# Move the low-part splits of up-projection tiles 8 to 87 from GpSimd to the Vector engine, interleaved with expert retrieval, and re-pace the prefetch of the next layer's modulation

A Trainium2 kernel in raw Bass, reviewed for correctness before it was run.

## The reference

~~~python
import jax, jax.numpy as jnp
from jax import lax
import numpy as np
D_MODEL = 1024
BATCH = 1
SEQ = 512
DEPTH = 2
CHUNK = 64
D_MIX = D_MODEL
D_CONV = D_MIX // 2
D_POOL = D_MIX - D_CONV
CONV_HEADS = 8
CONV_WIDTH = 31
POOL_WINDOWS = (2, 4, 8, 16)
N_POOL_GROUPS = len(POOL_WINDOWS)
POOL_GROUP = D_POOL // N_POOL_GROUPS
D_IN = 2 * D_CONV + D_POOL
PEER_HEADS = 8
N_KEYS = 128
N_EXPERTS = N_KEYS * N_KEYS
D_KEY = 256
D_HALF = D_KEY // 2
PEER_TOPK = 16
PEER_BLOCK = 128
EPS = 1e-6
kernel_name = "hybrid_conv_pool_peer_encoder"
def rmsnorm(x, g):
    xf = x.astype(jnp.float32)
    y = xf * lax.rsqrt(jnp.mean(xf * xf, axis=-1, keepdims=True) + EPS)
    return (y * g.astype(jnp.float32)).astype(x.dtype)
def modulate(h, shift, scale):
    return h * (1 + scale[:, None, :]) + shift[:, None, :]
def conv_mixer(z_val, z_gate, w_dw, b_dw, ln_g, ln_b):
    u = z_val * jax.nn.sigmoid(z_gate)
    y = lax.conv_general_dilated(
        u, w_dw[:, None, :], window_strides=(1,),
        padding=[(CONV_WIDTH - 1, 0)],
        dimension_numbers=("NWC", "WIO", "NWC"),
        feature_group_count=D_CONV) + b_dw
    yf = y.astype(jnp.float32)
    mu = jnp.mean(yf, axis=-1, keepdims=True)
    var = jnp.mean(jnp.square(yf - mu), axis=-1, keepdims=True)
    yn = (yf - mu) * lax.rsqrt(var + EPS) * ln_g.astype(jnp.float32) + ln_b.astype(jnp.float32)
    return jax.nn.silu(yn).astype(z_val.dtype)
def pool_mixer(z, w_grp, b_grp, scale):
    B, S, _ = z.shape
    zf = z.astype(jnp.float32)
    cs = jnp.cumsum(zf, axis=1)
    t1 = jnp.arange(1, S + 1, dtype=jnp.float32)[None, :, None]
    outs = []
    for g, w in enumerate(POOL_WINDOWS):
        sl = slice(g * POOL_GROUP, (g + 1) * POOL_GROUP)
        csg = cs[:, :, sl]
        lagged = jnp.pad(csg, ((0, 0), (w, 0), (0, 0)))[:, :S]
        cnt = jnp.minimum(t1, float(w))
        outs.append((csg - lagged) / cnt - zf[:, :, sl])
    p = jnp.concatenate(outs, axis=-1).astype(z.dtype).reshape(B, S, N_POOL_GROUPS, POOL_GROUP)
    y = jnp.einsum("bsgc,gcd->bsgd", p, w_grp) + b_grp
    return y.reshape(B, S, D_POOL) * scale
def peer(h, w_q, sub_keys, u_tab, v_tab):
    B, S, D = h.shape
    T = B * S
    hf = h.reshape(T, D)
    q = (hf @ w_q).reshape(T, PEER_HEADS, 2, D_HALF)
    s = jnp.einsum("thpd,hpkd->thpk", q, sub_keys).astype(jnp.float32)
    top_v, top_i = lax.top_k(s, PEER_TOPK)
    comb = (top_v[:, :, 0, :, None] + top_v[:, :, 1, None, :]).reshape(
        T, PEER_HEADS, PEER_TOPK * PEER_TOPK)
    best_v, best_j = lax.top_k(comb, PEER_TOPK)
    i1 = jnp.take_along_axis(top_i[:, :, 0], best_j // PEER_TOPK, axis=-1)
    i2 = jnp.take_along_axis(top_i[:, :, 1], best_j % PEER_TOPK, axis=-1)
    idx = (i1 * N_KEYS + i2).astype(jnp.int32)
    gate = jax.nn.softmax(best_v, axis=-1).astype(h.dtype)
    M = PEER_HEADS * PEER_TOPK
    nb = T // PEER_BLOCK
    xs = hf.reshape(nb, PEER_BLOCK, D)
    ids = idx.reshape(nb, PEER_BLOCK, M)
    gs = gate.reshape(nb, PEER_BLOCK, M)
    def block(args):
        xb, ib, gb = args
        a = jnp.einsum("tmd,td->tm", u_tab[ib], xb)
        wgt = gb * jax.nn.gelu(a, approximate=False)
        return jnp.einsum("tm,tmd->td", wgt, v_tab[ib])
    y = lax.map(block, (xs, ids, gs))
    return y.reshape(B, S, D)
def setup_inputs(seed: int = 0) -> dict:
    key = jax.random.key(seed)
    ks = jax.random.split(key, 24)
    f32 = jnp.float32
    D = D_MODEL
    def nrm(k, shape, scale):
        return jax.random.normal(k, shape, f32) * scale
    return {
        "x": nrm(ks[0], (BATCH, SEQ, D), 1.0),
        "c": nrm(ks[1], (BATCH, D), 1.0),
        "w_ada": nrm(ks[2], (DEPTH, D, 6 * D), 0.5 * D ** -0.5),
        "b_ada": nrm(ks[3], (DEPTH, 6 * D), 0.02),
        "norm1_g": 1.0 + nrm(ks[4], (DEPTH, D), 0.05),
        "norm2_g": 1.0 + nrm(ks[5], (DEPTH, D), 0.05),
        "w_in": nrm(ks[6], (DEPTH, D, D_IN), D ** -0.5),
        "w_out": nrm(ks[7], (DEPTH, D_MIX, D), D_MIX ** -0.5),
        "conv_w": nrm(ks[8], (DEPTH, CONV_WIDTH, D_CONV), CONV_WIDTH ** -0.5),
        "conv_b": nrm(ks[9], (DEPTH, D_CONV), 0.02),
        "conv_ln_g": 1.0 + nrm(ks[10], (DEPTH, D_CONV), 0.05),
        "conv_ln_b": nrm(ks[11], (DEPTH, D_CONV), 0.02),
        "pool_w": nrm(ks[12], (DEPTH, N_POOL_GROUPS, POOL_GROUP, POOL_GROUP), POOL_GROUP ** -0.5),
        "pool_b": nrm(ks[13], (DEPTH, N_POOL_GROUPS, POOL_GROUP), 0.02),
        "pool_scale": 1.0 + nrm(ks[14], (DEPTH, D_POOL), 0.1),
        "peer_wq": nrm(ks[15], (DEPTH, D, PEER_HEADS * D_KEY), D ** -0.5),
        "peer_keys": nrm(ks[16], (DEPTH, PEER_HEADS, 2, N_KEYS, D_HALF), D_HALF ** -0.5),
        "peer_u": nrm(ks[17], (DEPTH, N_EXPERTS, D), D ** -0.5),
        "peer_v": nrm(ks[18], (DEPTH, N_EXPERTS, D), (PEER_HEADS * PEER_TOPK) ** -0.5),
        "final_g": 1.0 + nrm(ks[19], (D,), 0.05),
    }
def reference(x, c, w_ada, b_ada, norm1_g, norm2_g, w_in, w_out, conv_w, conv_b,
              conv_ln_g, conv_ln_b, pool_w, pool_b, pool_scale, peer_wq, peer_keys,
              peer_u, peer_v, final_g):
    cond = jax.nn.silu(c)
    for l in range(DEPTH):
        mod = cond @ w_ada[l] + b_ada[l]
        sh1, sc1, g1, sh2, sc2, g2 = jnp.split(mod, 6, axis=-1)
        h = modulate(rmsnorm(x, norm1_g[l]), sh1, sc1)
        z = h @ w_in[l]
        ya = conv_mixer(z[..., :D_CONV], z[..., D_CONV:2 * D_CONV],
                        conv_w[l], conv_b[l], conv_ln_g[l], conv_ln_b[l])
        yb = pool_mixer(z[..., 2 * D_CONV:], pool_w[l], pool_b[l], pool_scale[l])
        mix = jnp.concatenate([ya, yb], axis=-1) @ w_out[l]
        x = x + g1[:, None, :] * mix
        h = modulate(rmsnorm(x, norm2_g[l]), sh2, sc2)
        x = x + g2[:, None, :] * peer(h, peer_wq[l], peer_keys[l], peer_u[l], peer_v[l])
    return rmsnorm(x, final_g)
_drawn_inputs = setup_inputs
def setup_inputs(seed=0):
    import zlib
    import numpy as np
    out = dict(_drawn_inputs(seed))
    spreads = {}
    factors = {'norm1_g': 3.355,
     'norm2_g': 8.0,
     'conv_b': 8.0,
     'conv_ln_g': 5.498,
     'conv_ln_b': 8.0,
     'pool_b': 8.0,
     'peer_wq': 2.858,
     'peer_keys': 2.828,
     'peer_u': 3.158,
     'peer_v': 2.842}
    for name, (base, spread) in spreads.items():
        noise = np.random.default_rng([zlib.crc32(name.encode()), seed]).standard_normal(out[name].shape)
        drawn = base * np.exp(spread * noise) if base else spread * noise
        out[name] = __import__('jax').numpy.asarray(drawn.astype(out[name].dtype))
    for name, factor in factors.items():
        out[name] = (out[name] * factor).astype(out[name].dtype)
    return out
~~~

## The kernel before

This version passed the check below.

Parts that the change does not touch are left out, as marked.

~~~python
import itertools
from contextlib import ExitStack
import concourse.bass as bass
from concourse import mybir
ALU = mybir.AluOpType
ACT = mybir.ActivationFunctionType
AX_X = mybir.AxisListType.X
F32 = mybir.dt.float32
F32R = mybir.dt.float32r
F16 = mybir.dt.float16
U32 = mybir.dt.uint32
I32 = mybir.dt.int32
P = 128
LOWEST = -3.4028234e38
GATE_UP = 16384.0
COL_NORM1, COL_NORM2, COL_BADA = 0, 8, 16
COL_CONVB, COL_LNG, COL_LNB, COL_POOLB, COL_POOLS, COL_CONVW = 64, 68, 72, 76, 80, 84
def hybrid_encoder(nc, x_in, c_in, ada_t, win_t, wout_t, wq_t, u_t, v_t, keys_in, poolw_in, small_in,
                   finalg_in, ident_in, out):
    DEPTH, N_ADA = ada_t.shape[0], ada_t.shape[1]
    D = ada_t.shape[3]
    KC = D // P
    LAST = DEPTH - 1
    T = x_in.shape[2]
    N_WIN, N_WOUT, N_WQ, N_U, N_V = (w.shape[1] for w in (win_t, wout_t, wq_t, u_t, v_t))
    CONV = N_WIN // 3
    TAPS = 31
    WINDOWS = (2, 4, 8, 16)
    HEADS, TOPK = N_WQ // 2, 16
    SEGS = 2 * HEADS
    TT = T // P
    EPS = 1e-6
    RING = 4
    SHARED = 4
    PE_TAPS = TAPS + SHARED
    OWN_LOW = N_WIN + 2
    SUM_LAG = 3
    ADDED = 5
    TAPS_PER_LOW = 6
    GATED_AT = {18: 1, 34: 2, 50: 3}
    BEGUN = 2
    EARLY_LATER = 4
    LATER_SLOTS = 4
    UPAD, ZPAD = TAPS - 1, max(WINDOWS)
    stages, base = {}, 0
    for name, n in (("win", N_WIN), ("wout", N_WOUT), ("wq", N_WQ), ("u", N_U), ("f", N_U + N_V)):
        assert n % RING == 0
        stages[name] = base
        base += n
    CHUNKS = base
    ROUNDS = stages["f"] // RING
    RINGS = 2 * RING
    TURNS_RING = (N_U + N_V) // RINGS
    NEXT_SLOTS = 8
    NEXT_FROM, PER_ROUND = 5, 4
    OWN_ADA = KC
    N_NEXT = OWN_ADA + N_ADA
    NEXT_ROUNDS = (N_NEXT - NEXT_SLOTS) // PER_ROUND
    ADA_FIRST = 2 * KC
    LATER = N_ADA - ADA_FIRST - OWN_ADA
    ADA_EARLY = 2
    RETRIEVING = 20 * N_U // 32
    DENSE = T // 2
    SPARSE = T - DENSE
    PICKS = HEADS * TOPK
    TURNS = SPARSE // P * PICKS
    FOUR = 4
    ROWS = 16
    TOK = 8
    GTOK = 64
    GBLOCKS = DENSE // GTOK
    EARLY, LATE = RETRIEVING + 2 * RING, DENSE // TOK
    STEP = 8
    BLOCKS = N_U // STEP
    FIRST_ADDS = (0, 0, 2, 2, 3, 3, 3, 3)
    FIRST_AT = tuple(itertools.accumulate(FIRST_ADDS, initial=0))
    CELLS_AHEAD = 12
    WEIGHED = 2 + TURNS // FOUR
    assert N_U == N_V and TURNS == ROWS * BLOCKS and ROWS == 2 * STEP == sum(FIRST_ADDS) and SPARSE == 2 * P
    ROWS_PER_CHUNK = ROWS // (N_U - EARLY - LATE)
    assert ROWS == ROWS_PER_CHUNK * (N_U - EARLY - LATE)
    GCH = GTOK // TOK
    PER_BANK = 512 // P
    SIDE = 2
    WIDE, NARROW, ROWS_WIDE = 16, 4, 3
    CANDS = ROWS_WIDE * WIDE + (TOPK - ROWS_WIDE) * NARROW
    ga_dram = nc.dram_tensor("ga_scratch", [N_U, P, SPARSE], F32, kind="Internal").ap()
    g_dram = nc.dram_tensor("g_scratch", [GBLOCKS, P, N_U, GTOK], F32, kind="Internal").ap()
    ctx = ExitStack()
    with ctx:
        def sb(name, shape, dt=F32):
            return ctx.enter_context(nc.sbuf_tensor(name, shape, dt))
        def sem(name):
            return ctx.enter_context(nc.semaphore(name))
# ... lines 95 to 97 left out
        h_lo = sb("h_lo", [P, KC, T], F32R)
        ring = sb("ring", [P, RING, KC * P])
        w_hi = sb("w_hi", [P, 2, KC * P], F32R)
        w_lo = sb("w_lo", [P, 2, KC * P], F32R)
        v_hi = sb("v_hi", [P, 2, T], F32R)
        v_lo = sb("v_lo", [P, 2, T], F32R)
# ... lines 104 to 106 left out
        z_pad = sb("z_pad", [P, CONV, ZPAD + T])
        keys = sb("keys", [P, SEGS * P])
        small = sb("small", [P, COL_CONVW + CONV * TAPS])
        ones = sb("ones", [P, P])
# ... lines 111 to 174 left out
        bank = ctx.enter_context(nc.psum_tensor("bank", [P, 8, 512], F32))
# ... lines 176 to 221 left out
        ROOTS = 3
# ... lines 223 to 226 left out
        def wait_lo(eng, l, first, n):
            eng.wait_ge(tile_used[n % RING], ROUNDS * l + first + (n // RING) + 2)
        def wait_fused_landed(eng, l, q, n):
            eng.wait_ge(fused_landed[n % RINGS], 16 * TURNS_RING * l + 32 * q + (16 * (n // RINGS) + 16))
# ... lines 231 to 242 left out
        def _(sp):
            sp.dma_start(x[:, :, :], x_in).then_inc(x_landed, 16)
            sp.dma_start(cond[:, :], c_in.to_broadcast([P, D])).then_inc(cond_landed, 16)
            sp.dma_start(finalg[:, :], finalg_in).then_inc(const_landed, 16)
            sp.dma_start(ident[:, :], ident_in).then_inc(const_landed, 16)
# ... lines 248 to 251 left out
            def load_tile(l, src, i, first, n):
                sp.wait_ge(tile_used[n % RING], ROUNDS * l + first + (n // RING + 1))
                sp.dma_start(ring[:, n % RING, :], src[l, i]).then_inc(tile_landed[n % RING], 16)
            def load_later(n):
                sp.wait_ge(later_used[n % LATER_SLOTS], n // LATER_SLOTS + 1)
                sp.dma_start(later(n), ada_t[0, ADA_FIRST + n]).then_inc(later_landed[n % LATER_SLOTS], 16)
            with sp.Fori(0, DEPTH) as l:
# ... lines 259 to 287 left out
                def load_next(turn, s):
                    sp.wait_ge(next_used[s], N_NEXT // NEXT_SLOTS * l + turn + 1)
                    sp.dma_start(ada_next[:, s, :], ada_t[(l + 1) % DEPTH, NEXT_SLOTS * (turn - 1) + s])\
                      .then_inc(next_landed[s], 16)
                def load_own(s):
                    sp.wait_ge(next_used[s], N_NEXT // NEXT_SLOTS * l + 1)
                    sp.dma_start(ada_next[:, s, :], ada_t[l, N_ADA - OWN_ADA + s]).then_inc(next_landed[s], 16)
                def up_round(r):
# ... lines 296 to 301 left out
                with sp.If(l < LAST):
                    sp.wait_ge(score_ready, SEGS * l + SEGS)
                    settle(sp)
                    for r in range(1, NEXT_FROM):
# ... lines 306 to 325 left out
                def fused_tiles(q, i):
                    fused_tile(u_t, STEP * q + i, q, 2 * i - 2)
                    fused_tile(v_t, STEP * q + (i - 2), q, 2 * i - 1)
                def fused_block(q, steps):
                    for i in steps:
                        fused_tiles(q, i)
                for s in range(RING):
                    sp.wait_ge(tile_used[s], ROUNDS * l + ROUNDS + 1)
                    if s < 2:
                        fused_tile(u_t, s, 0, s)
# ... lines 336 to 349 left out
        def _(pe):
            for s in range(RING):
                pe.nop().then_inc(tile_used[s], 1)
            for s in range(RINGS):
                pe.nop().then_inc(fused_used[s], 1)
# ... lines 355 to 391 left out
            IN_ORDER = list(range(KC))
# ... lines 393 to 401 left out
            def other_half(l):
# ... lines 403 to 413 left out
                for n in range(2):
# ... lines 415 to 419 left out
                    mm.then_inc(chunk_done, 1)
            def product(l, first, n, to, cols=slice(0, T), hi_of=wait_hi, lo_of=wait_lo):
                b = n % 2
                hi_of(pe, l, first, n)
# ... lines 424 to 433 left out
            with pe.Fori(0, DEPTH) as l:
# ... lines 435 to 482 left out
                def score(s):
                    pe.wait_ge(q_ready, N_WQ * l + (s + 1))
                    if s >= 2:
                        pe.wait_ge(score_ready, SEGS * l + (s - 1))
                    for a in range(TT):
                        mm = pe.matmul(bank[:, s % 2, a * P:(a + 1) * P], q_t[:, s, a * P:(a + 1) * P], keys_v[:, s, :],
# ... lines 489 to 498 left out
                def up_chunk(r, s):
                    pe.wait_ge(gelu_done, N_U * l + RING * r + s + 1)
                    product(l, r, stages["u"] + s, bank[:, s % 2, 0:SPARSE], slice(DENSE, T))
                pe.wait_ge(score_ready, SEGS * l + SEGS)
                settle(pe)
                with pe.Fori(0, RETRIEVING // RING + 1) as r:
# ... lines 505 to 528 left out
                def fused_up(q, i, n):
                    pe.wait_ge(act_done, N_U * l + STEP * q + (i + 1))
                    product(l, q, n, bank[:, 6 + i % 2, 0:DENSE], slice(0, DENSE), wait_fused_hi, wait_fused_lo)
                def sums_of(k):
                    return bank[:, k // 2, k % 2 * DENSE:(k % 2 + 1) * DENSE]
# ... lines 534 to 592 left out
        def _(act):
# ... lines 594 to 605 left out
            def root(n_root):
                act.preload_act_table(ACT.Sqrt)
                act.wait_ge(var_ready, n_root + 1)
                act.activation(norm_tmp[:, 1, TT:2 * TT], norm_tmp[:, 1, 0:TT], ACT.Sqrt).then_inc(root_ready, 1)
            def square(n_norm, k):
                act.wait_ge(x_new, KC * n_norm + (k + 1))
                act.activation(sq[:, k, :], x[:, k, :], ACT.Square).then_inc(squared, 1)
            with act.Fori(0, DEPTH) as l:
                def hi(first, n):
                    wait_landed(act, l, first, n)
                    wait_product(act, l, first, n - 2)
                    copy(w_hi[:, n % 2, :], ring[:, n % RING, :]).then_inc(split_hi, 1)
                act.dma_start(small[:, :], small_in[l]).then_inc(small_landed, 16)
                for k in range(KC):
# ... lines 620 to 635 left out
                BEGIN_AT = {6: 1, N_WIN - 1: 2}
# ... lines 637 to 696 left out
                def copy_score(s):
                    act.wait_ge(score_product, SEGS * l + (s + 1))
                    copy(scores[:, :, s, :], bank[:, s % 2, :].rearrange("p (a k) -> p a k", k=P)).then_inc(score_ready, 1)
                for n in range(N_WQ):
# ... lines 701 to 713 left out
                with act.Fori(0, RETRIEVING // RING) as r:
                    for s in range(RING):
                        hi(r, stages["u"] + s + 2)
                        gelu(r, s)
                act.wait_ge(retrieved, TT * l + TT)
                act.activation(gate[:, :, :], gate[:, :, :], ACT.Exp).then_inc(exp_done, 1)
                act.preload_act_table(ACT.Gelu)
# ... lines 721 to 748 left out
                def fused_hi(q, n):
                    wait_fused_landed(act, l, q, n)
                    wait_fused_product(act, l, q, n - 2)
                    copy(w_hi[:, n % 2, :], ring_of[n % RINGS]).then_inc(split_hi, 1)
                def fused_gelu(q, i):
                    act.wait_ge(w_ready, N_U * l + STEP * q + (i + 1))
# ... lines 755 to 803 left out
                for i in range(3, STEP):
                    fused(0 * l, i, range(FIRST_AT[i], FIRST_AT[i + 1]))
                with act.Fori(1, BLOCKS - 1) as q:
                    for i in range(STEP):
                        fused(q, i, range(2 * i, 2 * i + 2))
# ... lines 809 to 814 left out
        def _(pool):
            pool.memset(ones[:, :], 1.0).then_inc(consts_made, 1)
            pool.iota(iota_i, [[1, P]], base=0, channel_multiplier=0).then_inc(pool_step, 1)
            pool.wait_ge(pool_step, 1)
            pool.tensor_copy(iota_f[:, :], iota_i[:, 0:16]).then_inc(pool_step, 1)
            pool.tensor_copy(iota_b[:, :], iota_i).then_inc(consts_made, 1)
            pool.memset(row_base[:, :], 0.0).then_inc(consts_made, 1)
            pool.wait_ge(consts_made, 3)
            pool.iota(iota_i[:, 0:1], [[1, 1]], base=SPARSE - P, channel_multiplier=1).then_inc(pool_step, 1)
            pool.wait_ge(pool_step, 3)
            pool.tensor_copy(own_token[:, :], iota_i[:, 0:1]).then_inc(consts_made, 1)
            for l in range(DEPTH):
                pool.wait_ge(x_new, 2 * KC * l + KC)
                pool.memset(u_pad[:, :, 0:UPAD], 0.0)
                pool.memset(z_pad[:, :, 0:ZPAD], 0.0)
                pool.memset(psum_a[:, :, 0:ZPAD], 0.0).then_inc(pads_zeroed, 1)
                pool.wait_ge(pads_zeroed, l + 1)
                def lo(first, n):
                    wait_hi(pool, l, first, n)
                    pool.tensor_tensor(w_lo[:, n % 2, :], ring[:, n % RING, :], w_hi[:, n % 2, :].bitcast(F32),
                                       ALU.subtract).then_inc(tile_used[n % RING], 1)
                for n in range(OWN_LOW, N_WIN + RING):
                    lo(0, n)
                with pool.Fori(N_WIN // RING + 1, (stages["u"] + EARLY) // RING) as r:
                    for s in range(RING):
                        lo(r, s)
                pool.wait_ge(own_ready, l + 1)
                def fetch_row(n):
                    pool.indirect_dma_start(own_rows[n % ROWS], None, v_rows,
                                            bass.IndirectOffsetOnAxis(ap=own_i[:, n:n + 1].bitcast(U32), axis=0))\
                        .then_inc(rows_landed[n % ROWS], 16)
                def fetch_cell(n):
                    if n >= FOUR:
                        pool.wait_ge(cells_landed[n % FOUR], 16 * TURNS // FOUR * l + 16 * (n // FOUR))
                    pool.indirect_dma_start(own_w[:, n:n + 1], None, ga_cells,
                                            bass.IndirectOffsetOnAxis(ap=own_e[:, n:n + 1].bitcast(U32), axis=0))\
                        .then_inc(cells_landed[n % FOUR], 16)
                pool.wait_ge(gate_product, LATE * l + LATE + 2)
                for b in range(2):
                    pool.wait_ge(g_stored[b], 16 * (GBLOCKS // 2) * l + 16 * (GBLOCKS // 2) + 16)
                for n in range(ROWS):
                    pool.wait_ge(split_hi, CHUNKS * l + (stages["u"] + EARLY + LATE + n // ROWS_PER_CHUNK + 1))
                    fetch_row(n)
                for s in range(RING):
                    pool.wait_ge(ga_stored[s], 16 * (N_U // RING) * l + 16 * (N_U // RING) + 16)
                for n in range(CELLS_AHEAD):
                    fetch_cell(n)
                for n in range(ROWS, TURNS):
                    fetch_cell(n - ROWS + CELLS_AHEAD)
                    pool.wait_ge(rows_used, TURNS * l + n + 1)
                    fetch_row(n)
                for n in range(TURNS - ROWS + CELLS_AHEAD, TURNS):
                    fetch_cell(n)
        @block.vector
        def _(dve):
            steps = [0]
            POOL_STEPS = sum(w.bit_length() - 1 + 2 for w in WINDOWS)
            STEPS = 3 * 4 + 4 + (CONV - 1) * TAPS - SHARED + 1 - (CONV - 2) * BEGUN + POOL_STEPS + TT * (5 * (SEGS + HEADS) + 20) + 14
            for s in range(RING):
                dve.nop().then_inc(ada_used[s], 1)
            for s in range(LATER_SLOTS):
                dve.nop().then_inc(later_used[s], 1)
            for s in range(NEXT_SLOTS):
                dve.nop().then_inc(next_used[s], 1)
            dve.nop().then_inc(w_ready, RING)
            dve.nop().then_inc(rows_used, ROWS)
            dve.wait_ge(consts_made, 4)
            dve.tensor_scalar(inv_count[:, :], iota_f[:, :], 1.0, None, ALU.add).then_inc(dve_step, 1)
            dve.wait_ge(dve_step, 1)
            dve.reciprocal(inv_count[:, :], inv_count[:, :]).then_inc(dve_step, 1)
            dve.wait_ge(dve_step, 2)
            dve.wait_ge(const_landed, 32)
            dve.wait_ge(x_landed, 16)
            dve.nop().then_inc(x_new, KC)
            FIRST = 2
# ... lines 890 to 900 left out
            def first_modulation(start, end):
                with dve.Fori(start, end) as r:
                    for s in range(RING):
                        dve.wait_ge(ada_landed[s], 16 * r + 16)
                        modulate(s, RING * r + s)
            dve.wait_ge(cond_ready, 1)
            first_modulation(0, ADA_EARLY)
            def count(ins):
                steps[0] += 1
                ins.then_inc(dve_step, 1)
            def rstd(l, n_root, width):
                v, r0, r, t = (norm_tmp[:, 1, n * TT:(n + 1) * TT] for n in range(4))
                def link(ins):
                    count(ins)
                    dve.wait_ge(dve_step, STEPS * l + (FIRST + steps[0]))
                for a in range(TT):
                    cols = slice(a * P, (a + 1) * P)
                    ins = dve.scalar_tensor_tensor(norm_tmp[:, 2, cols], bank[:, 0, cols], 1.0 / width, ident[:, :],
# ... lines 919 to 937 left out
            with dve.Fori(0, DEPTH) as l:
                def link(ins):
                    count(ins)
                    dve.wait_ge(dve_step, STEPS * l + (FIRST + steps[0]))
                def lo_h(n_norm, n, col):
                    for k in range(KC):
                        dve.wait_ge(hi_ready_h, 3 * KC * l + (n + k + 1))
                        dve.scalar_tensor_tensor(h_lo[:, k, :], h[:, k, :], mod[:, col + k:col + k + 1],
                                                 h_hi[:, k, :].bitcast(F32), ALU.add, ALU.subtract).then_inc(lo_ready_h, 1)
                norm_roots(l, 2 * l, ROOTS * l)
                settle(dve)
# ... lines 949 to 953 left out
                for s in range(NEXT_SLOTS):
                    dve.wait_ge(next_used[s], N_NEXT // NEXT_SLOTS * l + 1)
                def add_bias(first, n):
                    link(dve.scalar_tensor_tensor(mod[:, first:first + n], mod_sum[:, first:first + n], 1.0,
# ... lines 958 to 964 left out
                def lo(n):
                    wait_hi(dve, l, 0, n)
                    dve.tensor_tensor(w_lo[:, n % 2, :], ring[:, n % RING, :], w_hi[:, n % 2, :].bitcast(F32),
                                      ALU.subtract).then_inc(tile_used[n % RING], 1)
                def some_later(start, end):
                    with dve.If(l < 1):
# ... lines 971 to 994 left out
                def conv(j, n_taps):
# ... lines 996 to 1000 left out
                    for k in range(BEGUN if j >= 1 else 0, n_taps):
# ... lines 1002 to 1004 left out
                        if k >= (2 * BEGUN if j >= 1 else 2):
                            dve.wait_ge(dve_step, STEPS * l + (FIRST + steps[0] - 1))
                        if k == 0:
                            count(dve.tensor_scalar(acc, src, w, small[:, COL_CONVB + j:COL_CONVB + j + 1], ALU.mult, ALU.add))
# ... lines 1009 to 1016 left out
                        if taps[0] in GATED_AT:
                            gated(GATED_AT[taps[0]])
                    dve.wait_ge(dve_step, STEPS * l + (FIRST + steps[0]))
                    both = dve.tensor_tensor(conv_y[:, j, :], conv_y[:, j, :], odd, ALU.add)
                    if n_taps < TAPS:
# ... lines 1022 to 1030 left out
                for g, w in enumerate(WINDOWS):
# ... lines 1032 to 1041 left out
                    link(dve.tensor_tensor(head, src[:, ZPAD:ZPAD + w], inv_count[:, 0:w], ALU.mult))
                    dve.tensor_tensor(pooled[:, g, 0:w], head, z_pad[:, g, ZPAD:ZPAD + w], ALU.subtract)\
                       .then_inc(pooled_ready, 1)
                    dve.wait_ge(pooled_ready, CONV * l + (g + 1))
                conv(2, TAPS - SHARED)
                dve.wait_ge(ln_summed, 2 * l + 1)
                for j in range(CONV):
# ... lines 1049 to 1071 left out
                                             x[:, n, :], ALU.mult, ALU.add).then_inc(x_new, 1)
                    with dve.If(l < 1):
                        modulate_later(KC + 2 * n)
                        if n < N_WOUT - 1:
                            modulate_later(KC + 2 * n + 1)
                norm_roots(l, 2 * l + 1, ROOTS * l + 2)
                settle(dve)
                with dve.If(l < 1):
                    modulate_later(3 * KC - 1)
                wait_later(3 * KC)
                add_bias(3 * KC, 2 * KC)
                gains(1, 4 * KC, COL_NORM2)
                scale(ROOTS * l + 2, coef[:, 1, :], scaled)
                lo_h(2 * l + 1, 2 * KC, 3 * KC)
                dve.wait_ge(lo_ready_h, 3 * KC * l + 3 * KC)
                def every(n, make):
                    for s in range(n):
                        count(make(s))
                    dve.wait_ge(dve_step, STEPS * l + (FIRST + steps[0]))
                    settle(dve)
                def top16(n, values, spare, v_of, i_of):
                    every(n, lambda s: dve.max(v_of(s)[:, 0:8], values(s)))
                    every(n, lambda s: dve.max_index(i_of(s)[:, 0:8], v_of(s)[:, 0:8], values(s)))
                    every(n, lambda s: dve.match_replace(spare(s), v_of(s)[:, 0:8], values(s), LOWEST))
                    every(n, lambda s: dve.max(v_of(s)[:, 8:16], spare(s)))
                    every(n, lambda s: dve.max_index(i_of(s)[:, 8:16], v_of(s)[:, 8:16], spare(s)))
                PAIR = 2 * TT
                big_s = big[:, 0:PAIR * P].rearrange("p (s k) -> p s k", k=P)
                for pair in range(SEGS // 2):
                    def seg(n):
                        return 2 * pair + n // TT, n % TT
                    dve.wait_ge(score_ready, SEGS * l + (2 * pair + 2))
                    settle(dve)
                    top16(PAIR, lambda n: scores[:, seg(n)[1], seg(n)[0], :], lambda n: big_s[:, n, :],
                          lambda n: vals[:, seg(n)[0], seg(n)[1], :], lambda n: idx_u[:, seg(n)[0], seg(n)[1], :])
                big_c = big[:, 0:HEADS * CANDS].rearrange("p (s k) -> p s k", k=CANDS)
                eq_4 = big2.bitcast(F16)[:, 0:SEGS * TOPK * TOPK].rearrange("p (s i k) -> p s i k", i=TOPK, k=TOPK)
                shape4 = [P, SEGS, TOPK, TOPK]
                wide = [P, HEADS, ROWS_WIDE, WIDE]
                narrow = [P, HEADS, TOPK - ROWS_WIDE, NARROW]
                v2_all = vals.rearrange("p (h e) a k -> p h e a k", e=2)
                ranks_2 = ranks.rearrange("p (h e) k -> p h e k", e=2)
                def heads(of):
                    return of.rearrange("p (h k) -> p h k", k=TOPK)
                bj_v = bj.rearrange("p (s k) -> p s k", k=TOPK)
                nexts = [0]
                dve.wait_ge(cond_copied, l + 1)
                def next_modulation(n):
                    settle(dve)
                    with dve.If(l < LAST):
                        for m in range(nexts[0], nexts[0] + n):
                            slot, turn = m % NEXT_SLOTS, m // NEXT_SLOTS
                            to = (m - OWN_ADA) % N_ADA
                            dve.wait_ge(next_landed[slot], 16 * (N_NEXT // NEXT_SLOTS) * l + 16 * turn + 16)
                            dve.scalar_tensor_tensor(ada_next[:, slot, :], ada_next[:, slot, :], 1.0, cond_p,
                                                     ALU.mult, ALU.mult, accum_out=mod_sum[:, to:to + 1])\
                               .then_inc(next_used[slot], 1)
                    nexts[0] += n
                    if nexts[0] - n < OWN_ADA <= nexts[0]:
                        settle(dve)
                        with dve.If(l < LAST):
                            for slot in range(OWN_ADA):
                                dve.wait_ge(next_used[slot], N_NEXT // NEXT_SLOTS * l + 2)
                            settle(dve)
                        add_bias(5 * KC, KC)
                for a in range(TT):
                    sc_c = scores[:, a, :, :].rearrange("p s k -> p (s k)")[:, 0:HEADS * CANDS]\
                        .rearrange("p (s k) -> p s k", k=CANDS)
                    v2 = v2_all[:, :, :, a, :]
                    at = ROWS_WIDE * WIDE
                    count(dve.tensor_tensor(big_c[:, :, 0:at].rearrange("p h (i j) -> p h i j", j=WIDE),
                                            v2[:, :, 0, 0:ROWS_WIDE].unsqueeze(3).to_broadcast(wide),
                                            v2[:, :, 1, :].unsqueeze(2).to_broadcast(wide), ALU.add))
                    link(dve.tensor_tensor(big_c[:, :, at:CANDS].rearrange("p h (i j) -> p h i j", j=NARROW),
                                           v2[:, :, 0, ROWS_WIDE:TOPK].unsqueeze(3).to_broadcast(narrow),
                                           v2[:, :, 1, 0:NARROW].unsqueeze(2).to_broadcast(narrow), ALU.add))
                    settle(dve)
                    top16(HEADS, lambda s: big_c[:, s, :], lambda s: sc_c[:, s, :], lambda s: best[:, s, :],
                          lambda s: bj_v[:, s, :])
                    next_modulation(5)
                    if a == 0:
                        dve.wait_ge(score_ready, SEGS * l + SEGS)
                        count(dve.tensor_copy(iota_rank, iota_b[:, 0:TOPK].unsqueeze(2).to_broadcast([P, TOPK, TOPK])))
                    count(dve.tensor_scalar(ja_u, bj, 4, None, ALU.logical_shift_right))
                    count(dve.tensor_scalar(jb_u, bj, 2, None, ALU.logical_shift_right))
                    count(dve.tensor_copy(idx_h[:, :, :], idx_u[:, :, a, :]))
                    count(dve.tensor_copy(j_f, bj))
                    dve.wait_ge(dve_step, STEPS * l + (FIRST + steps[0] - 2))
                    count(dve.tensor_copy(ja_f, ja_u))
                    link(dve.tensor_copy(jb_f, jb_u))
                    link(dve.scalar_tensor_tensor(ja_f, jb_f, float(ROWS_WIDE - at // NARROW), ja_f, ALU.add, ALU.max))
                    count(dve.tensor_copy(ranks_2[:, :, 0, :], heads(ja_f)))
                    link(dve.tensor_scalar(j_at, ja_f, float(NARROW), float(at - NARROW * ROWS_WIDE), ALU.mult, ALU.add))
                    link(dve.scalar_tensor_tensor(j_at, ja_f, float(WIDE), j_at, ALU.mult, ALU.min))
                    link(dve.tensor_tensor(ranks_2[:, :, 1, :], heads(j_f), heads(j_at), ALU.subtract))
                    link(dve.tensor_tensor(eq_4, ranks.unsqueeze(2).to_broadcast(shape4),
                                           iota_rank.unsqueeze(1).to_broadcast(shape4), ALU.is_equal))
                    link(dve.tensor_tensor(eq_4, eq_4, idx_h.unsqueeze(3).to_broadcast(shape4), ALU.mult))
                    next_modulation(5)
                    half = TOPK // 2
                    while half > 1:
                        link(dve.tensor_tensor(eq_4[:, :, 0:half, :], eq_4[:, :, 0:half, :], eq_4[:, :, half:2 * half, :],
                                               ALU.add))
                        half //= 2
                    eq_2 = eq_4.rearrange("p (h e) i k -> p h e i k", e=2)
                    for e, to in enumerate((i1_f, i2_f)):
                        ins = dve.tensor_tensor(heads(to[:, a, :]), eq_2[:, :, e, 0, :], eq_2[:, :, e, 1, :], ALU.add)
                        count(ins)
                    dve.wait_ge(dve_step, STEPS * l + (FIRST + steps[0]))
                    next_modulation(4)
                    dve.tensor_tensor(gate[:, a, :].rearrange("p (h k) -> p h k", k=TOPK), best[:, :, :],
                                      best[:, :, 0:1].to_broadcast([P, HEADS, TOPK]), ALU.subtract).then_inc(retrieved, 1)
                    dve.wait_ge(retrieved, TT * l + (a + 1))
                assert nexts[0] == N_NEXT, nexts
                dve.wait_ge(exp_done, l + 1)
                gate_v = gate.rearrange("p a (h k) -> p (a h) k", k=TOPK)
                link(dve.tensor_reduce(gsum, gate_v, AX_X, ALU.add))
                link(dve.reciprocal(ginv, gsum))
                dve.tensor_tensor(gate_v, gate_v, ginv.unsqueeze(2).to_broadcast([P, TT * HEADS, TOPK]), ALU.mult)\
                   .then_inc(gate_ready, 1)
                rows_f = rest[:, 0:TURNS]
                cells_f = rest[:, TURNS:2 * TURNS]
                halves = [slice(n * PICKS, (n + 1) * PICKS) for n in range(2)]
                for n, cols in enumerate(halves):
                    ins = dve.scalar_tensor_tensor(rows_f[:, cols], i1_f[:, TT - 2 + n, :], float(P), i2_f[:, TT - 2 + n, :],
                                                   ALU.mult, ALU.add)
                link(ins)
                link(dve.tensor_scalar(cells_f, rows_f, float(SPARSE), own_token[:, 0:1], ALU.mult, ALU.add))
                count(dve.tensor_scalar(cells_f[:, halves[0]], cells_f[:, halves[0]], float(-P), None, ALU.add))
                link(dve.tensor_scalar(rows_f, rows_f, row_base[:, 0:1], None, ALU.add))
                dve.tensor_copy(own_i.bitcast(U32), rows_f)
                dve.tensor_copy(own_e.bitcast(U32), cells_f)
                count(dve.tensor_scalar(row_base[:, :], row_base[:, :], float(N_U * P), None, ALU.add))
                dve.wait_ge(gate_ready, l + 1)
                link(dve.tensor_copy(own_g.rearrange("p (a m) -> p a m", a=2), gate[:, TT - 2:, :]))
                dve.nop().then_inc(own_ready, 1)
                dve.wait_ge(turned, l + 1)
                count(dve.tensor_copy(i1_t, bank[:, 2, 0:DENSE]))
                count(dve.tensor_copy(i2_t, bank[:, 3, 0:DENSE]))
                count(dve.tensor_copy(iota_side, iota_b[:, :].unsqueeze(2).to_broadcast([P, P, SIDE])))
                link(dve.tensor_scalar(ghi_t, bank[:, 4, 0:DENSE], GATE_UP, None, ALU.mult))
                link(dve.scalar_tensor_tensor(glo_t, bank[:, 4, 0:DENSE], GATE_UP, ghi_t, ALU.mult, ALU.subtract))
                settle(dve)
                with dve.Fori(0, LATE // RING) as r:
                    for s in range(RING):
                        b = s % 2
                        wait_hi(dve, l, r + (stages["u"] + EARLY) // RING, s)
                        dve.tensor_tensor(w_lo[:, b, :], ring[:, s, :], w_hi[:, b, :].bitcast(F32), ALU.subtract)\
                           .then_inc(tile_used[s], 1)
                        dve.wait_ge(gate_product, LATE * l + RING * r + (s + 1))
                        cols = bass.ds(RING * TOK * r + s * TOK, TOK)
                        shape = [P, TOK // SIDE, P, SIDE]
                        def along(of):
                            return of[:, cols].rearrange("p (g j) -> p g j", j=SIDE).unsqueeze(2).to_broadcast(shape)
                        table = iota_side.unsqueeze(1).to_broadcast(shape)
                        dve.tensor_tensor(hot1[:, b, 1, :, :, :], table, along(i1_t), ALU.is_equal).then_inc(hot_step, 1)
                        dve.tensor_tensor(hot2[:, b, :, :, :], table, along(i2_t), ALU.is_equal)
                        dve.wait_ge(hot_step, LATE * l + RING * r + s + 1)
                        dve.tensor_tensor(hot1[:, b, 0, :, :, :], hot1[:, b, 1, :, :, :], along(ghi_t), ALU.mult)
                        dve.tensor_tensor(hot1[:, b, 1, :, :, :], hot1[:, b, 1, :, :, :], along(glo_t), ALU.mult)\
                           .then_inc(hot_ready, 1)
                with dve.Fori((EARLY + LATE) // RING, N_U // RING) as r:
                    for s in range(RING):
                        wait_hi(dve, l, r + stages["u"] // RING, s)
                        dve.tensor_tensor(w_lo[:, s % 2, :], ring[:, s, :], w_hi[:, s % 2, :].bitcast(F32), ALU.subtract)\
                           .then_inc(tile_used[s], 1)
                for b in range(2):
                    dve.wait_ge(g_stored[b], 16 * (GBLOCKS // 2) * l + 16 * (GBLOCKS // 2) + 16)
                for to in (own_x, own_y):
                    dve.memset(to, 0.0).then_inc(own_weighed, 1)
                def low(q, n):
                    wait_fused_hi(dve, l, q, n)
                    dve.tensor_tensor(w_lo[:, n % 2, :], ring_of[n % RINGS], w_hi[:, n % 2, :].bitcast(F32), ALU.subtract)\
                       .then_inc(fused_used[n % RINGS], 1)
                def weights(q, i):
# ... lines 1247 to 1250 left out
                def low_weights(q, i):
                    dve.wait_ge(v_high, N_U * l + STEP * q + (i + 1))
                    dve.tensor_tensor(v_lo[:, i % 2, 0:DENSE], norm_tmp[:, i % RING, 0:DENSE],
                                      v_hi[:, i % 2, 0:DENSE].bitcast(F32), ALU.subtract).then_inc(w_ready, 1)
                def weigh(q, m):
                    for n in range(FOUR):
# ... lines 1257 to 1311 left out
def kernel(**inputs):
# ... lines 1313 to 1315 left out
    L = inputs["w_ada"].shape[0]
    D = inputs["w_ada"].shape[1]
    KC = D // P
    def tiles(w):
        n = w.shape[2] // P
        return np.ascontiguousarray(w.reshape(L, KC, P, n, P).transpose(0, 3, 2, 1, 4).reshape(L, n, P, KC * P))
    def columns(v):
        return v.reshape(L, -1, P).transpose(0, 2, 1)
    a = {k: np.asarray(v) for k, v in inputs.items()}
# ... lines 1325 to 1348 left out
    for name, v in arrays.items():
        arrays[name] = v = np.ascontiguousarray(v)
        args[name] = nc.dram_tensor(name, v.shape, mybir.dt.from_np(v.dtype), kind="ExternalInput").ap()
    seq = a["x"].shape[1]
    out = nc.dram_tensor("out", [P, KC, seq], F32, kind="ExternalOutput").ap()
# ... lines 1354 to 1357 left out
~~~

## The change

The low halves of up-projection tiles used to be computed on GpSimd while the Vector engine ran the top-k retrieval, and GpSimd is slow at two-input elementwise work. The change leaves GpSimd only the first `POOL_LOWS` tiles. The Vector engine does the rest, issuing one `low_up()` after roughly every `LOW_EVERY` columns of retrieval work, so that the tensor engine stays fed. The next-layer modulation steps now run four at a time after each ring turn of lows, and `NEXT_FROM` drops by one round so their tiles land in time. The large `eq_4` multiply is cut into quarters to give finer slots.

~~~diff
--- before.py
+++ after.py
@@ -51,16 +51,18 @@
     ROUNDS = stages["f"] // RING
     RINGS = 2 * RING
     TURNS_RING = (N_U + N_V) // RINGS
     NEXT_SLOTS = 8
-    NEXT_FROM, PER_ROUND = 5, 4
+    NEXT_FROM, PER_ROUND = 4, 4
     OWN_ADA = KC
     N_NEXT = OWN_ADA + N_ADA
     NEXT_ROUNDS = (N_NEXT - NEXT_SLOTS) // PER_ROUND
     ADA_FIRST = 2 * KC
     LATER = N_ADA - ADA_FIRST - OWN_ADA
     ADA_EARLY = 2
     RETRIEVING = 20 * N_U // 32
+    POOL_LOWS = 8
+    LOW_EVERY = 1650
     DENSE = T // 2
     SPARSE = T - DENSE
     PICKS = HEADS * TOPK
     TURNS = SPARSE // P * PICKS
@@ -834,9 +836,9 @@
                     pool.tensor_tensor(w_lo[:, n % 2, :], ring[:, n % RING, :], w_hi[:, n % 2, :].bitcast(F32),
                                        ALU.subtract).then_inc(tile_used[n % RING], 1)
                 for n in range(OWN_LOW, N_WIN + RING):
                     lo(0, n)
-                with pool.Fori(N_WIN // RING + 1, (stages["u"] + EARLY) // RING) as r:
+                with pool.Fori(N_WIN // RING + 1, (stages["u"] + POOL_LOWS) // RING) as r:
                     for s in range(RING):
                         lo(r, s)
                 pool.wait_ge(own_ready, l + 1)
                 def fetch_row(n):
@@ -868,9 +870,9 @@
         @block.vector
         def _(dve):
             steps = [0]
             POOL_STEPS = sum(w.bit_length() - 1 + 2 for w in WINDOWS)
-            STEPS = 3 * 4 + 4 + (CONV - 1) * TAPS - SHARED + 1 - (CONV - 2) * BEGUN + POOL_STEPS + TT * (5 * (SEGS + HEADS) + 20) + 14
+            STEPS = 3 * 4 + 4 + (CONV - 1) * TAPS - SHARED + 1 - (CONV - 2) * BEGUN + POOL_STEPS + TT * (5 * (SEGS + HEADS) + 23) + 14
             for s in range(RING):
                 dve.nop().then_inc(ada_used[s], 1)
             for s in range(LATER_SLOTS):
                 dve.nop().then_inc(later_used[s], 1)
@@ -1083,19 +1085,34 @@
                 gains(1, 4 * KC, COL_NORM2)
                 scale(ROOTS * l + 2, coef[:, 1, :], scaled)
                 lo_h(2 * l + 1, 2 * KC, 3 * KC)
                 dve.wait_ge(lo_ready_h, 3 * KC * l + 3 * KC)
-                def every(n, make):
+                work, lows_u = [0], [POOL_LOWS]
+                def low_up():
+                    n = lows_u[0]
+                    wait_hi(dve, l, 0, stages["u"] + n)
+                    dve.tensor_tensor(w_lo[:, n % 2, :], ring[:, n % RING, :], w_hi[:, n % 2, :].bitcast(F32),
+                                      ALU.subtract).then_inc(tile_used[n % RING], 1)
+                    lows_u[0] += 1
+                def passed(columns):
+                    work[0] += columns
+                    while work[0] >= LOW_EVERY and lows_u[0] < RETRIEVING + 2:
+                        work[0] -= LOW_EVERY
+                        low_up()
+                        if lows_u[0] % RING == 0 and nexts[0] < N_NEXT:
+                            next_modulation(PER_ROUND)
+                def every(n, make, columns=0):
                     for s in range(n):
                         count(make(s))
+                        passed(columns)
                     dve.wait_ge(dve_step, STEPS * l + (FIRST + steps[0]))
                     settle(dve)
-                def top16(n, values, spare, v_of, i_of):
-                    every(n, lambda s: dve.max(v_of(s)[:, 0:8], values(s)))
-                    every(n, lambda s: dve.max_index(i_of(s)[:, 0:8], v_of(s)[:, 0:8], values(s)))
-                    every(n, lambda s: dve.match_replace(spare(s), v_of(s)[:, 0:8], values(s), LOWEST))
-                    every(n, lambda s: dve.max(v_of(s)[:, 8:16], spare(s)))
-                    every(n, lambda s: dve.max_index(i_of(s)[:, 8:16], v_of(s)[:, 8:16], spare(s)))
+                def top16(n, values, spare, v_of, i_of, columns=0):
+                    every(n, lambda s: dve.max(v_of(s)[:, 0:8], values(s)), columns)
+                    every(n, lambda s: dve.max_index(i_of(s)[:, 0:8], v_of(s)[:, 0:8], values(s)), columns)
+                    every(n, lambda s: dve.match_replace(spare(s), v_of(s)[:, 0:8], values(s), LOWEST), columns)
+                    every(n, lambda s: dve.max(v_of(s)[:, 8:16], spare(s)), columns)
+                    every(n, lambda s: dve.max_index(i_of(s)[:, 8:16], v_of(s)[:, 8:16], spare(s)), columns)
                 PAIR = 2 * TT
                 big_s = big[:, 0:PAIR * P].rearrange("p (s k) -> p s k", k=P)
                 for pair in range(SEGS // 2):
                     def seg(n):
@@ -1141,53 +1158,70 @@
                     at = ROWS_WIDE * WIDE
                     count(dve.tensor_tensor(big_c[:, :, 0:at].rearrange("p h (i j) -> p h i j", j=WIDE),
                                             v2[:, :, 0, 0:ROWS_WIDE].unsqueeze(3).to_broadcast(wide),
                                             v2[:, :, 1, :].unsqueeze(2).to_broadcast(wide), ALU.add))
+                    passed(500)
                     link(dve.tensor_tensor(big_c[:, :, at:CANDS].rearrange("p h (i j) -> p h i j", j=NARROW),
                                            v2[:, :, 0, ROWS_WIDE:TOPK].unsqueeze(3).to_broadcast(narrow),
                                            v2[:, :, 1, 0:NARROW].unsqueeze(2).to_broadcast(narrow), ALU.add))
+                    passed(550)
                     settle(dve)
                     top16(HEADS, lambda s: big_c[:, s, :], lambda s: sc_c[:, s, :], lambda s: best[:, s, :],
-                          lambda s: bj_v[:, s, :])
-                    next_modulation(5)
+                          lambda s: bj_v[:, s, :], 300)
                     if a == 0:
                         dve.wait_ge(score_ready, SEGS * l + SEGS)
                         count(dve.tensor_copy(iota_rank, iota_b[:, 0:TOPK].unsqueeze(2).to_broadcast([P, TOPK, TOPK])))
                     count(dve.tensor_scalar(ja_u, bj, 4, None, ALU.logical_shift_right))
                     count(dve.tensor_scalar(jb_u, bj, 2, None, ALU.logical_shift_right))
                     count(dve.tensor_copy(idx_h[:, :, :], idx_u[:, :, a, :]))
                     count(dve.tensor_copy(j_f, bj))
+                    passed(1000)
                     dve.wait_ge(dve_step, STEPS * l + (FIRST + steps[0] - 2))
                     count(dve.tensor_copy(ja_f, ja_u))
                     link(dve.tensor_copy(jb_f, jb_u))
                     link(dve.scalar_tensor_tensor(ja_f, jb_f, float(ROWS_WIDE - at // NARROW), ja_f, ALU.add, ALU.max))
+                    passed(800)
                     count(dve.tensor_copy(ranks_2[:, :, 0, :], heads(ja_f)))
                     link(dve.tensor_scalar(j_at, ja_f, float(NARROW), float(at - NARROW * ROWS_WIDE), ALU.mult, ALU.add))
                     link(dve.scalar_tensor_tensor(j_at, ja_f, float(WIDE), j_at, ALU.mult, ALU.min))
                     link(dve.tensor_tensor(ranks_2[:, :, 1, :], heads(j_f), heads(j_at), ALU.subtract))
+                    passed(1300)
                     link(dve.tensor_tensor(eq_4, ranks.unsqueeze(2).to_broadcast(shape4),
                                            iota_rank.unsqueeze(1).to_broadcast(shape4), ALU.is_equal))
-                    link(dve.tensor_tensor(eq_4, eq_4, idx_h.unsqueeze(3).to_broadcast(shape4), ALU.mult))
-                    next_modulation(5)
+                    passed(2400)
+                    quarter = SEGS // 4
+                    for n in range(0, SEGS, quarter):
+                        some = slice(n, n + quarter)
+                        count(dve.tensor_tensor(eq_4[:, some, :, :], eq_4[:, some, :, :],
+                                                idx_h[:, some, :].unsqueeze(3).to_broadcast([P, quarter, TOPK, TOPK]),
+                                                ALU.mult))
+                        passed(1150)
+                    dve.wait_ge(dve_step, STEPS * l + (FIRST + steps[0]))
                     half = TOPK // 2
                     while half > 1:
                         link(dve.tensor_tensor(eq_4[:, :, 0:half, :], eq_4[:, :, 0:half, :], eq_4[:, :, half:2 * half, :],
                                                ALU.add))
+                        passed(half * P + 150)
                         half //= 2
                     eq_2 = eq_4.rearrange("p (h e) i k -> p h e i k", e=2)
                     for e, to in enumerate((i1_f, i2_f)):
                         ins = dve.tensor_tensor(heads(to[:, a, :]), eq_2[:, :, e, 0, :], eq_2[:, :, e, 1, :], ALU.add)
                         count(ins)
+                    passed(500)
                     dve.wait_ge(dve_step, STEPS * l + (FIRST + steps[0]))
-                    next_modulation(4)
                     dve.tensor_tensor(gate[:, a, :].rearrange("p (h k) -> p h k", k=TOPK), best[:, :, :],
                                       best[:, :, 0:1].to_broadcast([P, HEADS, TOPK]), ALU.subtract).then_inc(retrieved, 1)
+                    passed(300)
                     dve.wait_ge(retrieved, TT * l + (a + 1))
+                while lows_u[0] < RETRIEVING + 2:
+                    low_up()
                 assert nexts[0] == N_NEXT, nexts
                 dve.wait_ge(exp_done, l + 1)
                 gate_v = gate.rearrange("p a (h k) -> p (a h) k", k=TOPK)
+                low_up()
                 link(dve.tensor_reduce(gsum, gate_v, AX_X, ALU.add))
                 link(dve.reciprocal(ginv, gsum))
+                low_up()
                 dve.tensor_tensor(gate_v, gate_v, ginv.unsqueeze(2).to_broadcast([P, TT * HEADS, TOPK]), ALU.mult)\
                    .then_inc(gate_ready, 1)
                 rows_f = rest[:, 0:TURNS]
                 cells_f = rest[:, TURNS:2 * TURNS]
@@ -1201,17 +1235,22 @@
                 link(dve.tensor_scalar(rows_f, rows_f, row_base[:, 0:1], None, ALU.add))
                 dve.tensor_copy(own_i.bitcast(U32), rows_f)
                 dve.tensor_copy(own_e.bitcast(U32), cells_f)
                 count(dve.tensor_scalar(row_base[:, :], row_base[:, :], float(N_U * P), None, ALU.add))
+                low_up()
                 dve.wait_ge(gate_ready, l + 1)
                 link(dve.tensor_copy(own_g.rearrange("p (a m) -> p a m", a=2), gate[:, TT - 2:, :]))
                 dve.nop().then_inc(own_ready, 1)
+                low_up()
                 dve.wait_ge(turned, l + 1)
                 count(dve.tensor_copy(i1_t, bank[:, 2, 0:DENSE]))
                 count(dve.tensor_copy(i2_t, bank[:, 3, 0:DENSE]))
                 count(dve.tensor_copy(iota_side, iota_b[:, :].unsqueeze(2).to_broadcast([P, P, SIDE])))
+                low_up()
                 link(dve.tensor_scalar(ghi_t, bank[:, 4, 0:DENSE], GATE_UP, None, ALU.mult))
                 link(dve.scalar_tensor_tensor(glo_t, bank[:, 4, 0:DENSE], GATE_UP, ghi_t, ALU.mult, ALU.subtract))
+                while lows_u[0] < EARLY:
+                    low_up()
                 settle(dve)
                 with dve.Fori(0, LATE // RING) as r:
                     for s in range(RING):
                         b = s % 2
~~~

## The check

The check is the build for the chip, then a run in the instruction-level simulator with its race detector on. The run must end, and the outputs must be finite and agree with the reference within bounds. The ways it can end:

A. it passes
B. a data race: two accesses to the same memory (SBUF, PSUM or DRAM) that nothing orders, a PSUM bank conflict among them
C. a semaphore race: a wait that different increments can meet, or an increment or clear that is not ordered with a wait and can change what the wait sees
D. deadlock or hang: instructions wait on each other for ever, whether the build finds the cycle, the simulator stops, or the run times out
E. NaN or inf turns up in an output or on the way
F. wrong values: finite, but they differ from the reference by more than the check allows
G. a read of memory that was never written or still holds another tile's data, or an access out of bounds
H. the build refuses the kernel: no space, an operand or instruction that the hardware rules do not allow, or a check of the builder such as low-precision accumulation
I. the chip stops the program with an error

## The review, before the run

Constants used: N_WIN 12, N_WOUT 8, N_WQ 16, N_U 128, so `stages["u"]` = 36. RING is 4, RETRIEVING 80, EARLY 88, LATE 32, N_NEXT 56.

**Tile coverage.** The GpSimd loop now ends at (36+8)//4 = 11, so its last tile is chunk 43, which is up tile 7. `low_up` starts at 8. The LATE loop still starts at tile 88. `tile_used` still receives 41 increments per slot per layer, which the fused stage waits for.

**Number of lows.** Work per token block is 1050 + 12000 + 1000 + 800 + 1300 + 2400 + 4600 + 2242 + 500 + 300 = 26192. Four blocks give 104768, which is 63 lows, so `lows_u` reaches 71. The `while` loop takes it to 82, five single calls to 87, and the last `while` to 88 = EARLY.

**Modulation count.** Calls fire at `lows_u` = 12, 16, …, 64, which is 14 calls of 4 = 56. `assert nexts[0] == N_NEXT` holds, with the last call inside block 3. The `add_bias` branch is entered only at the step from 4 to 8. That falls at `passed(1000)` in block 0. The following `steps[0] - 2` wait stays sufficient because `link` has already waited for everything.

**dve_step.** One `link` became four `count`s, so +3 per block, matching 20 → 23. `low_up` increments only `tile_used`.

**Early use of `nexts`.** The score phase passes `columns=0`, so `passed` never enters its loop before `nexts` and `next_modulation` exist.

**w_lo, w_hi and ring reuse.** `low_up` waits for `wait_hi` of tile n. ScalarE's `hi` waits for product n-2, and that product waits for low n-2. This orders the write of `w_lo[n % 2]` after its last reader, and after the last GpSimd write at the handover from 7 to 8. `w_hi` reuse is ordered by the same chain. The ring reload waits on `tile_used`. The two engines' increments of one `tile_used` slot are ordered too: load 8 waits for low 4, and low 8 follows that load.

**Deadlock between SP and VectorE.** At call j, VectorE has finished lows up to 4j+11 and needs modulation tiles 4j to 4j+3. If SP issues four next-layer tiles per round from `NEXT_FROM`, the tiles for j ≥ 2 come in round j+2. Its up loads need lows only up to 4j+7, so one round is spare. SP's slot reuse needs modulation m-8, which is already done.

**Deadlock around Exp.** ScalarE issues `hi` through tile 81 before waiting for `retrieved`. The cap `RETRIEVING + 2` keeps `low_up` at n ≤ 81 until then. Lows 80 and 81 precede `exp_done`.

**After Exp.** The tensor engine's first up loop covers tiles 0 to 83. Lows 82 and 83 come before `gate_ready`. The `hi` of 84 and 85 need only products 82 and 83. Lows 86 and 87 need products 84 and 85 and stand after `turned`. This is consistent if the transposes follow that first loop and ScalarE's `hi` of 82 to 85 follows Exp directly; both bodies are left out. The old LATE loop already needed `hi` 88 before its first one-hot tables, so ScalarE and the tensor engine cannot hold back 86 and 87 for gate products.

**Last layer.** The `If(l < LAST)` body is skipped on VectorE, and SP loads next-layer tiles only under the same condition. Lows are unconditional.

**Numerics and shapes.** The subtraction is the same expression. The quarter slices of `eq_4` and `idx_h` cover 16 segments disjointly, and a full wait precedes the halving. No operand becomes PSUM on GpSimd.

**GpSimd after the loop.** It reaches `own_ready` sooner, but its row and cell fetches still wait on `gate_product`, `g_stored`, `split_hi` and `ga_stored`.

**Least trusted place.** The unseen SP body under `for r in range(1, NEXT_FROM):` now has three rounds instead of four in which to issue the eight `load_own` tiles. If it hardcodes two per round, slots 6 and 7 never land and VectorE hangs. A form written from the constants is safe if its rounds before `NEXT_FROM` cover all eight tiles. The order of the transposes against tiles 84 to 87 is the second such place.

A 79%, B 4%, C 2%, D 11%, E 0.5%, F 1.5%, G 0.5%, H 1%, I 0.5%.

Forecast: A

## The result

The version passed the check.

## An earlier try

An earlier version of this change deadlocked:

~~~text
DeadlockException: Deadlock detected!
simulate(): machine quiescent with 8 timeline(s) still parked — deadlock:
  core 0 I-13230: parked on SemWait { wait: SyncWait { sync_type: semaphore, id: 199, ant_name: Some("split_hi"), wait_mode: sem_ge_reg, wait_value: None, wait_reg: Some("DVE_tmp_13227") }, receive_overhead_ns: 7 }
  core 0 I-13231: parked on DeviceAcquire { device: Engine { engine: DVE, component: WAIT_STAGE }, role: OTHER, parts: DeviceParts { mask: 65535, mode: 0 } }
  core 0 I-13232: parked on DeviceAcquire { device: Engine { engine: DVE, component: WAIT_STAGE }, role: OTHER, parts: DeviceParts { mask: 65535, mode: 0 } }
  core 0 I-13234: parked on DeviceAcquire { device: Engine { engine: DVE, component: WAIT_STAGE }, role: OTHER, parts: DeviceParts { mask: 65535, mode: 0 } }
  core 0 I-15063: parked on SemWait { wait: SyncWait { sync_type: semaphore, id: 164, ant_name: Some("next_used2"), wait_mode: sem_ge_reg, wait_value: None, wait_reg: Some("SP_tmp_855") }, receive_overhead_ns: 0 }
[cut]
~~~

From that version to this one:

~~~diff
--- before.py
+++ after.py
@@ -46,19 +46,19 @@
     for name, n in (("win", N_WIN), ("wout", N_WOUT), ("wq", N_WQ), ("u", N_U), ("f", N_U + N_V)):
         assert n % RING == 0
         stages[name] = base
         base += n
     CHUNKS = base
     ROUNDS = stages["f"] // RING
     RINGS = 2 * RING
     TURNS_RING = (N_U + N_V) // RINGS
     NEXT_SLOTS = 8
-    NEXT_FROM, PER_ROUND = 5, 4
+    NEXT_FROM, PER_ROUND = 4, 4
     OWN_ADA = KC
     N_NEXT = OWN_ADA + N_ADA
     NEXT_ROUNDS = (N_NEXT - NEXT_SLOTS) // PER_ROUND
     ADA_FIRST = 2 * KC
     LATER = N_ADA - ADA_FIRST - OWN_ADA
     ADA_EARLY = 2
     RETRIEVING = 20 * N_U // 32
     POOL_LOWS = 8
     LOW_EVERY = 1650
@@ -1092,18 +1092,20 @@
                     wait_hi(dve, l, 0, stages["u"] + n)
                     dve.tensor_tensor(w_lo[:, n % 2, :], ring[:, n % RING, :], w_hi[:, n % 2, :].bitcast(F32),
                                       ALU.subtract).then_inc(tile_used[n % RING], 1)
                     lows_u[0] += 1
                 def passed(columns):
                     work[0] += columns
                     while work[0] >= LOW_EVERY and lows_u[0] < RETRIEVING + 2:
                         work[0] -= LOW_EVERY
                         low_up()
+                        if lows_u[0] % RING == 0 and nexts[0] < N_NEXT:
+                            next_modulation(PER_ROUND)
                 def every(n, make, columns=0):
                     for s in range(n):
                         count(make(s))
                         passed(columns)
                     dve.wait_ge(dve_step, STEPS * l + (FIRST + steps[0]))
                     settle(dve)
                 def top16(n, values, spare, v_of, i_of, columns=0):
                     every(n, lambda s: dve.max(v_of(s)[:, 0:8], values(s)), columns)
                     every(n, lambda s: dve.max_index(i_of(s)[:, 0:8], v_of(s)[:, 0:8], values(s)), columns)
@@ -1159,19 +1161,18 @@
                                             v2[:, :, 1, :].unsqueeze(2).to_broadcast(wide), ALU.add))
                     passed(500)
                     link(dve.tensor_tensor(big_c[:, :, at:CANDS].rearrange("p h (i j) -> p h i j", j=NARROW),
                                            v2[:, :, 0, ROWS_WIDE:TOPK].unsqueeze(3).to_broadcast(narrow),
                                            v2[:, :, 1, 0:NARROW].unsqueeze(2).to_broadcast(narrow), ALU.add))
                     passed(550)
                     settle(dve)
                     top16(HEADS, lambda s: big_c[:, s, :], lambda s: sc_c[:, s, :], lambda s: best[:, s, :],
                           lambda s: bj_v[:, s, :], 300)
-                    next_modulation(5)
                     if a == 0:
                         dve.wait_ge(score_ready, SEGS * l + SEGS)
                         count(dve.tensor_copy(iota_rank, iota_b[:, 0:TOPK].unsqueeze(2).to_broadcast([P, TOPK, TOPK])))
                     count(dve.tensor_scalar(ja_u, bj, 4, None, ALU.logical_shift_right))
                     count(dve.tensor_scalar(jb_u, bj, 2, None, ALU.logical_shift_right))
                     count(dve.tensor_copy(idx_h[:, :, :], idx_u[:, :, a, :]))
                     count(dve.tensor_copy(j_f, bj))
                     passed(1000)
                     dve.wait_ge(dve_step, STEPS * l + (FIRST + steps[0] - 2))
@@ -1189,32 +1190,30 @@
                     passed(2400)
                     quarter = SEGS // 4
                     for n in range(0, SEGS, quarter):
                         some = slice(n, n + quarter)
                         count(dve.tensor_tensor(eq_4[:, some, :, :], eq_4[:, some, :, :],
                                                 idx_h[:, some, :].unsqueeze(3).to_broadcast([P, quarter, TOPK, TOPK]),
                                                 ALU.mult))
                         passed(1150)
                     dve.wait_ge(dve_step, STEPS * l + (FIRST + steps[0]))
-                    next_modulation(5)
                     half = TOPK // 2
                     while half > 1:
                         link(dve.tensor_tensor(eq_4[:, :, 0:half, :], eq_4[:, :, 0:half, :], eq_4[:, :, half:2 * half, :],
                                                ALU.add))
                         passed(half * P + 150)
                         half //= 2
                     eq_2 = eq_4.rearrange("p (h e) i k -> p h e i k", e=2)
                     for e, to in enumerate((i1_f, i2_f)):
                         ins = dve.tensor_tensor(heads(to[:, a, :]), eq_2[:, :, e, 0, :], eq_2[:, :, e, 1, :], ALU.add)
                         count(ins)
                     passed(500)
                     dve.wait_ge(dve_step, STEPS * l + (FIRST + steps[0]))
-                    next_modulation(4)
                     dve.tensor_tensor(gate[:, a, :].rearrange("p (h k) -> p h k", k=TOPK), best[:, :, :],
                                       best[:, :, 0:1].to_broadcast([P, HEADS, TOPK]), ALU.subtract).then_inc(retrieved, 1)
                     passed(300)
                     dve.wait_ge(retrieved, TT * l + (a + 1))
                 while lows_u[0] < RETRIEVING + 2:
                     low_up()
                 assert nexts[0] == N_NEXT, nexts
                 dve.wait_ge(exp_done, l + 1)
                 gate_v = gate.rearrange("p a (h k) -> p (a h) k", k=TOPK)
~~~

## Which parts matter

Each of these was run through the same check:

- the change without its part at lines 1163 to 1170 (from `count(dve.tensor_copy(ranks_2[:, :, 0, :], heads(ja_f)))`) of the kernel before: was refused by the build ("AssertionError: [694] /   line 1384, in kernel: hybrid_encoder(nc, out=out, **args) /   line 870, in hybrid_encoder: @block.vector")

## Why

**The earlier try decides the riskiest place.** On the Vector engine, `low_up` waits in `wait_hi` for `split_hi`. Later in code order stands the `next_modulation` whose `.then_inc(next_used[slot], 1)` frees a prefetch slot. On SP, `load_next` starts with `sp.wait_ge(next_used[s], ...)`, ahead of later `load_tile` calls. The dump has the Vector engine parked on `split_hi` and SP on `next_used2`. So the Vector engine waits for a high part; ScalarE would make it from a tile that SP has not loaded, while SP waits for a modulation behind that same low. The ScalarE link is inferred, because the dump is cut and SP's round body is left out.

The count fits. One token block is 26192 columns of `passed`. The old fixed calls of 5, 5 and 4 left 42 modulations done from block 2's last call (47 lows) to block 3's first (55 lows). Lows 48 to 55, up tiles 55 to 62, stood in that gap. The next unused modulation was 42, and 42 % 8 = 2. The only other old count that leaves slot 2 next is 10, with a single low after it. Which of the two stuck is not printed; 42 is the likelier.

**What holds now.** `if lows_u[0] % RING == 0 and nexts[0] < N_NEXT: next_modulation(PER_ROUND)` ties four modulations to each four lows. Before the 55th low, 13 calls have used 52 tiles instead of 42. The 14 calls at `lows_u` 12 to 64 give 56, so `assert nexts[0] == N_NEXT` passes at build. `NEXT_FROM` also went from 5 to 4. By this reading the tie is what frees slot 2 in time. If the left-out rounds follow the constant, starting the prefetch a round earlier brings SP's wait on `next_used` forward and serves the other direction, tiles landing before their modulation. Neither alone was run.

**Step numbering.** Splitting the `eq_4` multiply turns one `link` into four `count`s: three more per block, twelve per layer. `STEPS` with 23 is 706. Without the part around the split, the build refused with `[694]`, which is 706 - 12. That reads as the step total; the assert itself is not printed. An unmatched 20 would give 694 against 706 steps, and by that reading the build would refuse it too. The run says nothing about pacing, because it stopped at build.

**Buffers across the handover.** Up tiles 0 to 7 are GpSimd's and tiles from 8 on are the Vector engine's. `hi` holds `wait_product(act, l, first, n - 2)` before it writes `w_hi[:, n % 2, :]`, and `low_up` waits for that high part. So `w_lo[:, n % 2, :]` is rewritten only after product n-2. The ring slot is reloaded after `tile_used`, which also keeps the two engines' increments of one slot apart. Starting at 7 or at 9 would have doubled or skipped one increment (not run).

**The cap.** ScalarE's retrieval loop issues `hi` up to tile 81 and then waits for `retrieved`. The bound `lows_u[0] < RETRIEVING + 2` keeps low 82 behind the last `retrieved`. At `LOW_EVERY = 1650` only 63 lows fall inside the blocks, so the cap does not bind. A much smaller spacing without it would hang (not run).

**Bias step inside the blocks.** The call that takes `nexts` from 4 to 8 reaches `add_bias`. It falls at `passed(1000)` in block 0, and its `link` waits for all earlier steps, so the next wait on `steps[0] - 2` is still sufficient.

**Not settled.** The order of lows 82 to 87 against the transposes, and the SP body with `load_own` in rounds 1 to 3, rest on lines left out. The pass shows that they fit, not by what margin.

## On a chip

The pass leaves speed and pace open: by the skill page "SBUF — State Buffer", a Vector instruction with two SBUF inputs contends with a GpSimd instruction that reads SBUF, and the moved subtractions have two SBUF inputs. But `hi` of tile 9 waits for product 7, so of GpSimd's eight up-tile lows at most that of tile 7 can overlap a moved one. Nothing shown was run on a chip, so whether `LOW_EVERY` keeps the tensor engine fed there is open.

## The review in hindsight

The forecast was right. The deciding steps were the counts: 63 lows inside the blocks, 14 calls of four making 56, and three extra steps per block matching 20 to 23. The last agrees with the refused build, whose `[694]` is 12 short of 706.

The review also looked at the right pair, SP against the Vector engine, and gave D its largest share after A. One step there was right but thin. It worked out what SP needs before it can bring the tiles of call j, but closed the other direction with "SP's slot reuse needs modulation m-8, which is already done." and gave no numbers. That is the edge on which the earlier try stuck, with SP parked on `next_used2`. Counting modulations against lows at the widest gap would have backed it with numbers: 52 used before the 55th low now, against 42 with the fixed calls.

Its least trusted place, the eight `load_own` tiles in three rounds, did not fail. Its caution about the left-out SP body was fair.

## What to carry to other kernels

When work moves onto an engine that also frees another queue's buffers, count both directions at the widest gap: what the loader needs freed before the next load, and what the engine needs loaded before it can free. Fixed batches between paced steps can pass a total-count assert and still deadlock; releasing buffers in step with the consumption that the loader follows narrows that gap. When one step is split into several, update the per-trip semaphore constant with it.
